# A change to a kernel

A Trainium2 kernel in Tile for eight cores. Each change is traced through the code before it is run; then its result is given, and at the end why.

## The inputs

From the reference program:

~~~python
D_MODEL = 1024
BATCH = 1
SEQ = 512
DEPTH = 2
D_FF = 4 * D_MODEL
EPS = 1e-6
NEG_BIG = -1e30
M_HEADS = 4
M_DIM = D_MODEL // 16
M_WIDTH = M_HEADS * M_DIM
M_CONV = 4
M_CHUNK = 128
A_HEADS = 4
A_DIM = D_MODEL // 16
A_WIDTH = A_HEADS * 2 * A_DIM
ROT_DIM = A_DIM // 4
ROPE_THETA = 500000.0
Q_BLOCK = 128
H_HEADS = 4
H_DK = D_MODEL // 16
H_DV = D_MODEL // 16
H_WIDTH = H_HEADS * H_DV
H_CHUNK = 64
D_MIX = M_WIDTH + A_WIDTH + H_WIDTH
M_COLS = 4 * M_WIDTH + 2 * M_HEADS
A_COLS = 3 * A_WIDTH
H_COLS = 4 * H_WIDTH
D_IN = M_COLS + A_COLS + H_COLS
kernel_name = 'hymba_style_mlstm_diffattn_hgrn2'
_drawn_inputs = setup_float32
def setup_float32(seed: int = 0) -> dict:
    key = jax.random.key(0)
    ks = jax.random.split(key, 20)
    f32 = jnp.float32
    nrm = lambda k, shp, s: jax.random.normal(k, shp, f32) * s
    f_bias = jnp.broadcast_to(jnp.linspace(3.0, 6.0, M_HEADS, dtype=f32), (DEPTH, M_HEADS))
    mlstm_gate_b = jnp.stack([nrm(ks[4], (DEPTH, M_HEADS), 0.1), f_bias + nrm(ks[5], (DEPTH, M_HEADS), 0.1)], axis=1)
    return {
        'x': jax.random.normal(ks[0], (BATCH, SEQ, D_MODEL), f32),
        'norm1_g': 1.0 + nrm(ks[1], (DEPTH, D_MODEL), 0.02),
        'w_in': nrm(ks[2], (DEPTH, D_MODEL, D_IN), D_MODEL ** -0.5),
        'mlstm_conv_w': nrm(ks[3], (DEPTH, M_CONV, 2 * M_WIDTH), M_CONV ** -0.5),
        'mlstm_gate_b': mlstm_gate_b,
        'mlstm_norm_g': 1.0 + nrm(ks[6], (DEPTH, M_DIM), 0.02),
        'diff_q_norm_g': 1.0 + nrm(ks[7], (DEPTH, A_DIM), 0.02),
        'diff_k_norm_g': 1.0 + nrm(ks[8], (DEPTH, A_DIM), 0.02),
        'diff_lambda': nrm(ks[9], (DEPTH, 4, A_DIM), 0.1),
        'diff_subln_g': 1.0 + nrm(ks[10], (DEPTH, 2 * A_DIM), 0.02),
        'hgrn_lb_param': nrm(ks[11], (DEPTH, H_HEADS * H_DK), 1.0),
        'hgrn_norm_g': 1.0 + nrm(ks[12], (DEPTH, H_DV), 0.02),
        'w_out': nrm(ks[13], (DEPTH, D_MIX, D_MODEL), D_MIX ** -0.5),
        'norm2_g': 1.0 + nrm(ks[14], (DEPTH, D_MODEL), 0.02),
        'w_up': nrm(ks[15], (DEPTH, D_MODEL, D_FF), D_MODEL ** -0.5),
        'w_down': nrm(ks[16], (DEPTH, D_FF, D_MODEL), D_FF ** -0.5),
    }
def setup_float32(seed=0):
    import zlib
    import numpy as np
    out = dict(_drawn_inputs(seed))
    spreads = {}
    factors = {'mlstm_norm_g': 8.0,
     'diff_q_norm_g': 4.968,
     'diff_k_norm_g': 4.705,
     'diff_subln_g': 4.471,
     'hgrn_lb_param': 3.101,
     'hgrn_norm_g': 8.0}
    for name, (base, spread) in spreads.items():
        noise = np.random.default_rng([zlib.crc32(name.encode()), seed]).standard_normal(out[name].shape)
        drawn = base * np.exp(spread * noise) if base else spread * noise
        out[name] = __import__('jax').numpy.asarray(drawn.astype(out[name].dtype))
    for name, factor in factors.items():
        out[name] = (out[name] * factor).astype(out[name].dtype)
    return out
def setup_inputs():
    return {k: jnp.asarray(v).astype(jnp.bfloat16) for k, v in setup_float32(0).items()}
~~~

## The kernel

This version passes the check below. Parts that the changes do not touch are left out, as marked.

~~~python
import math
import ml_dtypes
import numpy as np
import concourse.bass as bass
import concourse.tile as tile
from concourse import mybir
AF = mybir.ActivationFunctionType
ALU = mybir.AluOpType
AX = mybir.AxisListType
BF = mybir.dt.bfloat16
F32 = mybir.dt.float32
G8 = [list(range(8))]
T = 512
EPS = 1e-6
DBG = None
LEVELS = [64, 32, 16, 8, 4, 2, 1]
def input_shard_spec():
    c8 = ("core_a", "core_b", "hbm")
    return {
        "w_out": (None, None, c8),
        "w_up": (None, None, c8),
        "w_down": (None, c8, None),
    }
def _consts():
# ... lines 25 to 69 left out
    c["F"] = np.concatenate([np.eye(128), inc], axis=1).astype(np.float32)
    return c
def kernel(tc, ins, outs):
    nc = tc.nc
    C = _consts()
    pid = nc.partition_id()
    h4 = pid % 4
    def dump(name, ap):
        if DBG is not None:
            shp = list(ap.shape)
            d = nc.dram_tensor("dbg_" + name, shp, ap.dtype)
            DBG.append(("dbg_" + name, shp))
            nc.sync.dma_start(out=d[:] if len(shp) == 2 else d[:, :, :], in_=ap)
    with tc.tile_pool(name="sb", bufs=1) as sb, tc.tile_pool(name="wk", bufs=2) as wk, tc.tile_pool(
        name="ps", bufs=8, space=bass.MemoryType.PSUM
    ) as ps, tc.manual_schedule(engines={mybir.EngineType.PE, mybir.EngineType.SP}):
        nc.scalar.preload_act_table_set("natural_log_exp_and_others")
        def pt(name):
            return ps.tile([128, 512], F32, name=name, tag="b")
        def ptb(name):
            return ps.tile([128, 1024], BF, name=name, tag="b")
        V, S, PE, POOL = nc.vector, nc.scalar, nc.tensor, nc.gpsimd
        def warm(n, p):
            for _ in range(n):
                PE.matmul(p[:], cid[:], filler[:], start=True, stop=True)
        x_ap = ins["x"]
        xin = sb.tile([128, 4, 1024], BF, name="xin", tag="part")
        xo = sb.tile([128, 4, 128], BF, name="xo")
        cid = sb.tile([128, 128], BF, name="cid")
        spg = sb.tile([8, 128], BF, name="spg")
        spo = sb.tile([4, 128], BF, name="spo")
# ... lines 101 to 104 left out
        sp = sb.tile([16, 128], BF, name="sp")
        nc.vector.memset(sp[:], 0.0)
        rowp = sb.tile([1, 768], BF, name="rowp")
        nc.gpsimd.memset(rowp[:], 0.0)
        win = [sb.tile([128, 8, 514], BF, name=f"win{l}") for l in range(2)]
        wo = [sb.tile([128, 8, 128], BF, name=f"wo{l}") for l in range(2)]
        wu = [sb.tile([128, 8, 512], BF, name=f"wu{l}") for l in range(2)]
        wd = [sb.tile([128, 4, 1024], BF, name=f"wd{l}") for l in range(2)]
        cA = sb.tile([128, 384], BF, name="cA")
        cB = sb.tile([128, 17 * 128], BF, name="cB")
        cT = cB[:, 0:2048].bitcast(F32)
        trif = sb.tile([128, 128], F32, name="trif")
        cT_d = nc.inline_tensor(C["T"], name="c_T")
        cA_d = nc.inline_tensor(C["A"], name="c_A")
        cB_d = nc.inline_tensor(C["B"], name="c_B")
        cF_d = nc.inline_tensor(C["F"], name="c_F")
        def load_win(l):
            w = ins["w_in"][l].rearrange("(k p) c -> p k c", p=128)
            def piece(dst, base, stride, n):
                nc.sync.dma_start(out=win[l][:, :, dst : dst + n], in_=w[:, :, bass.ds(h4 * stride + base, n)])
            return piece
        def load_win_a(l):
            piece = load_win(l)
            for j in (1, 0, 2):
                piece(128 * j, 1032 + 512 * j, 128, 128)
        def load_win_b(l):
            piece = load_win(l)
            for dst, base in (
                (0, 0), (64, 256), (192, 2824), (256, 768), (320, 3336), (386, 512), (450, 3080),
            ):
                piece(dst, base, 64, 64)
            piece(384, 1024, 1, 1)
            piece(385, 1028, 1, 1)
            piece(128, 2568, 64, 64)
        def load_rest(l):
            woap = ins["w_out"][l]
            nc.sync.dma_start(out=wo[l][:, 0:4, :], in_=woap[256:768, :].rearrange("(s p) c -> p s c", p=128))
            nc.sync.dma_start(out=wo[l][0:64, 4:8, :], in_=woap[0:256, :].rearrange("(s p) c -> p s c", p=64))
            nc.sync.dma_start(out=wo[l][64:128, 4:8, :], in_=woap[768:1024, :].rearrange("(s p) c -> p s c", p=64))
            nc.sync.dma_start(out=wu[l][:], in_=ins["w_up"][l].rearrange("(k p) c -> p k c", p=128))
            nc.sync.dma_start(out=wd[l][:], in_=ins["w_down"][l].rearrange("(k p) c -> p k c", p=128))
# ... lines 146 to 186 left out
        ones = sb.tile([128, 128], BF, name="ones")
        V.memset(ones[:], 1.0)
        filler = sb.tile([128, 512], BF, name="filler")
        POOL.memset(filler[:], 1.0)
        onesf = sb.tile([128, 128], F32, name="onesf")
        V.memset(onesf[:], 1.0)
        epst = sb.tile([128, 1], F32, name="epst")
        V.memset(epst[:], EPS)
        nrow = sb.tile([1, 512], F32, name="nrow")
        POOL.memset(nrow[:], -1e30)
        scol = sb.tile([128, 1], F32, name="scol")
        V.memset(scol[0:64, :], 1.0)
        V.memset(scol[64:128, :], 0.125)
        zr = sb.tile([128, 4], F32, name="zr")
# ... lines 201 to 203 left out
        gcol = sb.tile([128, 12], F32, name="gcol")
        V.tensor_copy(gcol[:, 0:8], p[:, 0:8])
        identf = sb.tile([128, 128], F32, name="identf")
        V.tensor_copy(identf[:], cid[:])
        sst = sb.tile([128, 4], F32, name="sst0")
        def first_stats(bs):
            for b in bs:
                xsq = wk.tile([128, 1024], BF, name="xsq", tag="xsq", bufs=1)
                S.activation(xsq[:], xin[:, b, :], AF.Square, accum_out=sst[:, b : b + 1])
        def x_tiles(nm, extra=(2, 2)):
            return [
                sb.tile([128, 8, 128 + extra[h]], F32, name=f"x{nm}h{h}", tag=f"xall{h}", bufs=2) for h in range(2)
            ]
        def xtok(xa, k, b):
            return bf(xa[b // 2])[:, k, 128 * (b % 2) : 128 * (b % 2) + 128]
        def bf(t):
            return t[:].bitcast(BF)
        xall = x_tiles("0")
        xres = sb.tile([128, 512], F32, name="xres0")
        def first_res():
            p = ptb("xot")
            for b in range(4):
                PE.transpose(p[:, b * 128 : (b + 1) * 128], xo[:, b, :], cid[:])
            PE.transpose(p[:, 512:516], spo[:], cid[0:4, 0:4])
            V.tensor_copy(xres[:], p[:, 0:512])
            V.tensor_copy(gcol[:, 8:12], p[:, 512:516])
        def first_x(xlo=None):
            first_stats((0, 1))
            for k in range(8):
# ... lines 233 to 236 left out
                for h in range(2):
                    ph = p[:, 256 * h : 256 * h + 256]
                    xh = bf(xall[h])[:, k, 0:256]
                    if xlo is not None or k % 4 == 3:
                        S.activation(xh, ph, AF.Copy, scale=g)
                    else:
                        V.tensor_scalar(xh, ph, g, None, op0=ALU.mult)
                    if xlo is not None:
                        V.scalar_tensor_tensor(xlo[h][:, k, :], ph, g, xh, op0=ALU.mult, op1=ALU.subtract)
                if xlo is None and k == 3:
                    first_stats((2,))
            first_stats((2, 3) if xlo is not None else (3,))
        pc = sb.tile([128, 16], F32, name="pc")
        rb = sb.tile([128, 768], F32, name="rb")
        nlam = sb.tile([128, 2], F32, name="nlam")
        dg = sb.tile([128, 2, 4, 128], BF, name="dg")
        def small_cols():
            p = ptb("spt")
            PE.transpose(p[:, 0:16], sp[:], cid[0:16, 0:16])
            V.tensor_copy(pc[:], p[:, 0:16])
        def small_rows(n):
            for a in range(0, n, 512):
                m = min(512, n - a)
                p = pt("rbp")
                PE.matmul(p[:, 0:m], ones[0:1, :], rowp[:, a : a + m], start=True, stop=True)
                S.copy(rb[:, a : a + m], p[:, 0:m])
        def params_a():
# ... lines 264 to 266 left out
            lp = sb.tile([128, 4, 64], F32, name="lp")
            rl = rb[:, 0:512].rearrange("p (a two d) -> p a two d", two=2, d=64)
            POOL.tensor_tensor(lp[:], rl[:, :, 0, :], rl[:, :, 1, :], op=ALU.mult)
            ls = sb.tile([128, 4], F32, name="ls")
# ... lines 271 to 279 left out
        def lower_bound(p0, p1, shape, nm):
            mx = sb.tile(shape, F32, name=nm + "mx")
            e = [sb.tile(shape, F32, name=f"{nm}e{i}") for i in range(2)]
# ... lines 283 to 289 left out
            lb = sb.tile(shape, F32, name=nm + "lb")
            V.tensor_tensor(lb[:], e[1][:], mx[:], op=ALU.mult)
            return lb, e[0], mx
        def rstd_act(out, in_, scale, eps=True):
            if eps:
                S.activation(out, in_, AF.Ln, scale=scale, bias=epst[0 : in_.shape[0], :])
            else:
                S.activation(out, in_, AF.Ln, scale=scale)
            S.activation(out, out, AF.Exp, scale=-0.5)
        def rstd_into(r, ss, power, hs=slice(0, 4)):
            S.activation(r[:, hs], ss[:, hs], AF.Ln, scale=1.0 / 1024, bias=epst[:])
            S.activation(r[:, hs], r[:, hs], AF.Exp, scale=power)
        def token_rstd(ss, nm, power):
            r = sb.tile([128, 4], F32, name="tr" + nm, tag="tr")
            rstd_into(r, ss, power)
            return r
        def diag4(cols, nm):
            d = sb.tile([128, 4, 128], F32, name="d4" + nm, tag="d4")
            V.tensor_tensor(
                d[:], identf[:].unsqueeze(1).to_broadcast([128, 4, 128]),
                cols[:].unsqueeze(2).to_broadcast([128, 4, 128]), op=ALU.mult,
            )
            return d[:].rearrange("p b t -> p (b t)")
        def rank_sum(xh, ss, h):
            n = xh.shape[2] - 128
            V.tensor_reduce(
                ss[:, 2 * h + 2 - n : 2 * h + 2], xh[:, :, 128:].rearrange("p r b -> p b r"), axis=AX.X, op=ALU.add
            )
        def project(p, w, c0, xa, h, extra=None):
            hs = slice(256 * h, 256 * h + 256)
            for k in range(8):
                PE.matmul(p[:, hs], w[:, k, c0 : c0 + 128], bf(xa[h])[:, k, 0:256], start=k == 0, stop=extra is None and k == 7)
                if extra is not None:
                    PE.matmul(p[:, hs], w[:, k, c0 : c0 + 128], extra[h][:, k, :], start=False, stop=k == 7)
        def project_tok(w, xa, b):
            p = pt("ptok")
            for k in range(8):
                PE.matmul(p[:, 0:322], xtok(xa, k, b), w[:, k, 192:514], start=k == 0, stop=k == 7)
            return p
        def row_cast(p, cols, b0, n):
            r = wk.tile([128, 8], BF, name="rhl", tag="rhl")
            V.tensor_copy(r[:, 0:n], cols[:, b0 : b0 + n])
            V.tensor_tensor(r[:, 4 : 4 + n], cols[:, b0 : b0 + n], r[:, 0:n], op=ALU.subtract)
            for i in range(2):
                d = wk.tile([128, n, 128], BF, name="rd", tag=f"rd{i}")
                V.tensor_tensor(
                    d[:], cid[:].unsqueeze(1).to_broadcast([128, n, 128]),
                    r[:, 4 * i : 4 * i + n].unsqueeze(2).to_broadcast([128, n, 128]), op=ALU.mult,
                )
                PE.matmul(p, ones[:], d[:].rearrange("p b t -> p (b t)"), start=i == 0, stop=i == 1)
        def row_tile(nm):
            return sb.tile([128, 512], F32, name="rs" + nm, tag="rs")
        def row_rstd(rc, rs, h):
            p = pt("prs")
            row_cast(p[:, 0:256], rc, 2 * h, 2)
            S.copy(rs[:, 256 * h : 256 * h + 256], p[:, 0:256])
        def out_t(tok, mixT, h):
            p = ptb("mt")
            for j in range(2):
                PE.transpose(p[:, j * 128 : (j + 1) * 128], tok[:, 2 * h + j, :], cid[:])
            V.tensor_copy(mixT[:, 256 * h : 256 * h + 256], p[:, 0:256])
        def mixer_a(l, xa, sst, tok, mixT, sfx, pre=None):
            w = win[l]
            xlo = None
            if l == 0:
                xlo = [sb.tile([128, 8, 256], BF, name=f"xlo{h}", tag=f"gath{h}") for h in range(2)]
# ... lines 356 to 359 left out
            e4 = sb.tile([128, 4], F32, name="e4" + sfx, tag="Ae4")
            ed = sb.tile([128, 4, 128], F32, name="ed" + sfx, tag="d4")
            us = [wk.tile([128, 512], F32, name="qu", tag="f0", bufs=2) for j in range(2)]
            sqs = [wk.tile([128, 512], BF, name="qsq", tag="qsq", bufs=2) for j in range(2)]
            t1s = [wk.tile([128, 512], F32, name="t1", tag="f1", bufs=2) for j in range(2)]
            t2s = [wk.tile([128, 512], F32, name="t2", tag="f2", bufs=2) for j in range(2)]
            rk = wk.tile([128, 512], F32, name="qr", tag="f3", bufs=1)
            qf = sb.tile([128, 512], F32, name="qf" + sfx, tag="Aqf")
            kf = sb.tile([128, 512], F32, name="kf" + sfx, tag="Akf")
            qs = sb.tile([128, 4, 2], F32, name="qs" + sfx, tag="Aqs")
            v = sb.tile([128, 4, 128], BF, name="v" + sfx, tag="Av")
            pgs = []
            def gains():
                for j in range(2):
                    pgs.append(wk.tile([128, 128], F32, name="pg", tag="pg", bufs=2))
                    POOL.tensor_scalar(pgs[j][:], perm, g0[j], None, op0=ALU.mult)
            def norm_eps(b0, b1):
                bs, n = slice(b0, b1), b1 - b0
                V.tensor_scalar(e4[:, bs], sst[:, bs], EPS / 1024, EPS * EPS, op0=ALU.mult, op1=ALU.add)
                V.tensor_tensor(
                    ed[:, bs, :], identf[:].unsqueeze(1).to_broadcast([128, n, 128]),
                    e4[:, bs].unsqueeze(2).to_broadcast([128, n, 128]), op=ALU.mult,
                )
            def copies(b0, b1, pk, pq):
                ts = slice(128 * b0, 128 * b1)
                for j, p_ in ((1, pk), (0, pq)):
                    S.copy(us[j][:, ts], p_[:, ts])
                    S.activation(sqs[j][:, ts], us[j][:, ts], AF.Square)
            def rope(b0, b1):
                bs, ts, n = slice(b0, b1), slice(128 * b0, 128 * b1), b1 - b0
                if n == 4:
                    mk, mq, rots = pt("mk")[:], pt("mq"), [pt("rot0")[:], pt("rot1")[:]]
                else:
                    mq, rot = pt("mq"), pt("rot")
                    mk, mq, rots = mq[:, 0:256], mq[:, 256:264], [rot[:, 0:256], rot[:, 256:512]]
                PE.matmul(mk, onesf[:], ed[:, bs, :].rearrange("p b t -> p (b t)"), start=True, stop=False)
                PE.matmul(rots[1], pgs[1][:], us[1][:, ts], start=True, stop=True)
                PE.matmul(mk, bo, sqs[1][:, ts], start=False, stop=True)
                rstd_act(rk[:, ts], mk, 1.0, eps=False)
                PE.matmul(rots[0], pgs[0][:], us[0][:, ts], start=True, stop=True)
                for b in range(b0, b1):
                    PE.matmul(mq[:, 2 * (b - b0) : 2 * (b - b0) + 2], sqs[0][:, b * 128 : (b + 1) * 128], bo[:, 0:128:64], start=True, stop=True)
                V.tensor_tensor(
                    qs[:, bs, :], mq[:, 0 : 2 * n].rearrange("p (b c) -> p b c", c=2),
                    e4[:, bs].unsqueeze(2).to_broadcast([128, n, 2]), op=ALU.add,
                )
                rstd_act(qs[:, bs, :], qs[:, bs, :], 1.0, eps=False)
                for j in (1, 0):
                    t1, t2 = t1s[j], t2s[j]
                    V.scalar_tensor_tensor(t1[:, ts], us[j][:, ts], g0[j], cosT[:, ts], op0=ALU.mult, op1=ALU.mult)
                    V.tensor_tensor(t2[:, ts], rots[j], sinT[:, ts], op=ALU.mult)
                    V.tensor_tensor((qf, t1)[j][:, ts], t1[:, ts], t2[:, ts], op=ALU.add)
                    if j == 1:
                        V.tensor_tensor(kf[:, ts], t1[:, ts], rk[:, ts], op=ALU.mult)
            def project_v(b0, b1, pv):
                for b in range(b0, b1):
                    for k in range(8):
                        PE.matmul(
                            pv[:, b * 128 : (b + 1) * 128], xtok(xa, k, b), w[:, k, 256:384],
                            start=k == 0, stop=k == 7,
                        )
                for b in range(b0, b1):
                    S.activation(v[:, b, :], pv[:, b * 128 : (b + 1) * 128], AF.Copy, scale=rc[:, b : b + 1])
            low = []
            def scores(i, idle=0):
                n = (i + 1) * 128
                e = [wk.tile([128, 512 if i > 1 else 256], BF, name="e", tag=f"e{i // 2}", bufs=4) for c in range(2)]
                mx = wk.tile([128, 2], F32, name="mx", tag="mx", bufs=4)
                sm = wk.tile([128, 2], F32, name="sm", tag="sm", bufs=4)
                if i < 2:
                    if not low:
                        low.extend(pt("psc") for c in range(2))
                    s = [p[:, 128 * i : 128 * i + n] for p in low]
                else:
                    s = [pt("psc")[:, 0:n] for c in range(2)]
                for c in range(2):
                    warm(idle * (1 - c), low[0] if i < 2 else None)
                    cb = 64 * c
                    PE.matmul(s[c], qf[cb : cb + 64, i * 128 : n], kf[cb : cb + 64, 0:n], start=True, stop=False)
                    PE.matmul(s[c][:, i * 128 : n], cid[:], neg, start=False, stop=True)
                    V.tensor_reduce(mx[:, c : c + 1], s[c], axis=AX.X, op=ALU.max, negate=True)
                    V.tensor_tensor(mx[:, c : c + 1], mx[:, c : c + 1], qs[:, i, c : c + 1], op=ALU.mult)
                for c in range(2):
                    S.activation(
                        e[c][:, 0:n], s[c], AF.Exp, bias=mx[:, c : c + 1], scale=qs[:, i, c : c + 1], accum_out=sm[:, c : c + 1]
                    )
                return e, sm
            def weights(i, sm):
                V.reciprocal(sm[:], sm[:])
                dgs = wk.tile([128, 2, 128], BF, name="dgr", tag="dgr", bufs=3)
                V.tensor_scalar(dgs[:, 0, :], cid[:], sm[:, 0:1], None, op0=ALU.mult)
                V.tensor_scalar(dgs[:, 1, :], cid[:], sm[:, 1:2], nlam[:, l : l + 1], op0=ALU.mult, op1=ALU.mult)
                return dgs
            def values(i, es, sm, idle=0):
                n = (i + 1) * 128
# ... lines 455 to 461 left out
                at = wk.tile([128, 512], BF, name="at", tag="at")
                if i % 2 == 0:
                    S.copy(at[:, 0:n], ap_[:, 0:n])
                else:
                    V.tensor_copy(at[:, 0:n], ap_[:, 0:n])
                o = pt("po")
                for j in range(i + 1):
                    PE.matmul(o[:, 0:128], at[:, j * 128 : (j + 1) * 128], v[:, j, :], start=j == 0, stop=j == i)
                osq = wk.tile([128, 128], F32, name="osq", tag="f4")
                ss = wk.tile([128, 1], F32, name="ss", tag="ss")
                S.activation(osq[:], o[:, 0:128], AF.Square, accum_out=ss[:])
                rstd_act(ss[:], ss[:], 1.0 / 128)
                V.scalar_tensor_tensor(
                    tok[:, i, :], o[:, 0:128], ss[:], rb[:, 512 + 128 * l : 640 + 128 * l], op0=ALU.mult, op1=ALU.mult
                )
            if l == 0:
# ... lines 478 to 480 left out
                        project(p_, w, c0, xa, h, xlo)
                first_res()
                rc = sb.tile([128, 4], F32, name="rc0a", tag="rc")
                rstd_into(rc, sst, -0.5)
                norm_eps(0, 4)
                params_a()
                gains()
                copies(0, 4, pk, pq)
                rope(0, 4)
                project_v(0, 4, pt("pv"))
                sc1 = scores(1, 4)
                sc0 = scores(0)
            else:
                (pq, pk), rc, rs_in = pre
                gains()
                norm_eps(0, 2)
                copies(0, 2, pk, pq)
                rope(0, 2)
                pv = pt("pv")
                project_v(0, 2, pv)
                rs_in()
                rank_sum(xa[1], sst, 1)
                rstd_into(rc, sst, -0.5, slice(2, 4))
                norm_eps(2, 4)
                project(pk, w, 128, xa, 1)
                project(pq, w, 0, xa, 1)
                copies(2, 4, pk, pq)
                sc1 = scores(1)
                rope(2, 4)
                sc0 = scores(0)
                project_v(2, 4, pv)
            sc3 = scores(3)
            sc2 = scores(2)
            values(1, *sc1)
            values(0, *sc0)
            out_t(tok, mixT, 0)
            values(3, *sc3)
            values(2, *sc2)
        def mixer_b(l, xa, sst, tok, mixT, sfx, pre=None):
            w = win[l]
            cmask2 = cB[:, 1536:1920].rearrange("p (a t) -> p a t", a=12)
            negm = cB[:, 2048:2176]
            def st(shape, dt, nm, **kw):
                return sb.tile(shape, dt, name=nm + sfx, tag="B" + nm, **kw)
            G = st([128, 4, 130], F32, "G")
            L3 = st([128, 4, 64], F32, "L3")
            vh = st([128, 4, 2, 65], BF, "vh")
            gi = st([128, 4, 2], F32, "gi")
            AT = st([128, 2, 2, 128], BF, "AT")
            nrc = st([128, 4], F32, "nrc")
            ub = st([128, 516], BF, "ub")
            POOL.memset(vh[:, :, :, 64:65], 1.0)
            POOL.memset(ub[:, 0:3], 0.0)
            def tok_post(b, p):
                rcb = rc[:, b : b + 1]
                V.tensor_scalar(nrc[:, b : b + 1], rcb, -1.0, None, op0=ALU.mult)
                S.activation(L3[:, b, :], p[:, 0:64], AF.Exp, scale=nrc[:, b : b + 1])
                S.activation(G[:, b, :], p[:, 64:194], AF.Copy, scale=rcb)
            def tok_rest(b, p):
                S.activation(
                    vh[:, b, :, 0:64], p[:, 194:322].rearrange("p (a d) -> p a d", a=2), AF.Copy, scale=rc[:, b : b + 1]
                )
# ... lines 543 to 546 left out
            def forget(b0, b1):
                bs, n = slice(b0, b1), b1 - b0
                e = L3[:, bs, :]
                bh = lambda t: t[:].rearrange("p j h d -> p h j d")[:, b0 // 2 : b1 // 2]
                hj = lambda t: t.rearrange("p (h j) d -> p h j d", j=2)
                V.tensor_scalar(e, e, 1e17, None, op0=ALU.min)
                if l == 0:
                    S.activation(ld[:, bs, :], e, AF.Ln, bias=1.0)
                    V.tensor_scalar(bh(lh), hj(ld[:, bs, :]), -1.0, None, op0=ALU.mult)
                    for h in range(b0 // 2, b1 // 2):
                        V.scalar_tensor_tensor(
                            ll[:, :, h, :], ld[:, 2 * h : 2 * h + 2, :], -1.0, lh[:, :, h, :], op0=ALU.mult, op1=ALU.subtract
                        )
                else:
                    V.tensor_tensor(l2[:, bs, :], e, lbr[0][:].unsqueeze(1).to_broadcast([128, n, 64]), op=ALU.mult)
                    S.activation(e, e, AF.Ln, bias=1.0)
# ... lines 563 to 575 left out
            def gates(b0, b1):
                bs, n = slice(b0, b1), b1 - b0
                V.tensor_tensor(gi[:, bs, :], G[:, bs, 128:130], gb.unsqueeze(1).to_broadcast([128, n, 2]), op=ALU.add)
                fx = gi[:, bs, 1]
                V.scalar_tensor_tensor(ax[:, bs], fx, -1.0, fx, op0=ALU.mult, op1=ALU.max)
                S.activation(ax[:, bs], ax[:, bs], AF.Exp, scale=-1.0)
                S.activation(ax[:, bs], ax[:, bs], AF.Ln, bias=1.0)
                V.scalar_tensor_tensor(lfm[:, bs], fx, 0.0, ax[:, bs], op0=ALU.min, op1=ALU.subtract)
                c0 = max(b0, 1)
                V.tensor_tensor_scan(
                    lfc[:, c0:b1], lfm[:, c0 - 1 : b1 - 1], zr[:, c0:b1], lfc[:, c0 - 1 : c0], op0=ALU.add, op1=ALU.add
                )
            def gate_sum(b0, b1):
                bs = slice(b0, b1)
                pF = pt("pF")
                PE.matmul(pF[:, bs], trif[:], lfm[:, bs], start=True, stop=False)
                PE.matmul(pF[:, bs], onesf[:], lfc[:, bs], start=False, stop=True)
                V.tensor_copy(Fc[:, bs], pF[:, bs])
                V.tensor_tensor(gc[:, bs], gi[:, bs, 0], Fc[:, bs], op=ALU.subtract)
                V.tensor_scalar(gk[:, bs], gc[:, bs], -math.log(32.0), None, op0=ALU.add)
            def gate_max(b0, b1):
                pr = pt("pr")
                for b in range(b0, b1):
                    PE.transpose(pr[0:1, 128 * b : 128 * b + 128], gc[:, b : b + 1], identf[:])
                ts = slice(128 * b0, 128 * b1)
                V.tensor_tensor_scan(
                    mrow[:, ts], pr[0:1, ts], nrow[:, ts], 0.0 if b0 == 0 else mrow[:, 128 * b0 - 1 : 128 * b0], op0=ALU.max, op1=ALU.max
                )
            xqf = wk.tile([128, 2, 256], F32, name="xqf", tag="f2", bufs=2)
            def hgrn_in(h):
                ts = slice(256 * h, 256 * h + 256)
                for a in range(2):
                    ps_ = slice(64 * a, 64 * a + 64)
                    V.tensor_tensor(xqf[64 * h : 64 * h + 64, a, :], pqf[ps_, ts], rs[ps_, ts], op=ALU.mult)
            def conv_in(h):
                V.tensor_tensor(
                    ub[:, 3 + 256 * h : 259 + 256 * h], pm[:, 256 * h : 256 * h + 256], rs[:, 256 * h : 256 * h + 256], op=ALU.mult
                )
            def conv(h):
                for j in range(4):
                    PE.matmul(
                        pcv[:, 256 * h : 256 * h + 256], dg[:, l, j, :], ub[:, j + 256 * h : j + 256 * h + 256], start=j == 0, stop=j == 3
                    )
            sgo = st([128, 4, 64], F32, "sgo")
            sgg = st([128, 4, 64], F32, "sgg")
            def out_gates():
                th = st([128, 4, 128], F32, "th")
                S.activation(th[:], G[:, :, 0:128], AF.Tanh, scale=0.5)
                V.scalar_tensor_tensor(
                    sgo[:], th[:, :, 0:64], 1.0, rb[:, 64 * l : 64 * l + 64].unsqueeze(1).to_broadcast([128, 4, 64]), op0=ALU.add, op1=ALU.mult
                )
                V.scalar_tensor_tensor(sgg[:], th[:, :, 64:128], 1.0, xg[:], op0=ALU.add, op1=ALU.mult)
            if l == 0:
# ... lines 629 to 632 left out
                rc = sb.tile([128, 4], F32, name="rc0b", tag="rc")
                rstd_into(rc, sst, -0.5)
                rs = row_tile("0")
                for h in range(2):
# ... lines 637 to 659 left out
                first_res()
            else:
                (pm, pqf), rc, x_in = pre
                rs = row_tile("1")
                row_rstd(rc, rs, 0)
                ptoks = [project_tok(w, xa, b) for b in range(2)]
                x_in()
                conv_in(0)
                hgrn_in(0)
                tok_post(0, ptoks[0])
                tok_rest(0, ptoks[0])
                tok_post(1, ptoks[1])
                rank_sum(xa[1], sst, 1)
                rstd_into(rc, sst, -0.5, slice(2, 4))
                tok_rest(1, ptoks[1])
                forget(0, 2)
# ... lines 676 to 700 left out
            tc_ = wk.tile([128, 512], F32, name="tc", tag="f1", bufs=2)
# ... lines 702 to 705 left out
                hgrn_in(0)
            hgrn_in(1)
            tq = wk.tile([128, 2, 256], F32, name="tq", tag="f2", bufs=2)
            S.activation(tq[:], xqf[:], AF.Tanh, scale=0.5)
            q2 = st([128, 256], BF, "q2")
            k2 = st([128, 256], BF, "k2")
            V.scalar_tensor_tensor(kb[:], tc_[64:128, :], 1.0, pcv[64:128, :], op0=ALU.add, op1=ALU.mult)
            V.scalar_tensor_tensor(qk[:], tc_[0:64, :], 1.0, pcv[0:64, :], op0=ALU.add, op1=ALU.mult)
            V.scalar_tensor_tensor(q2[:], tq[:, 0, :], 1.0, xqf[:, 0, :], op0=ALU.add, op1=ALU.mult)
            if l == 0:
                V.tensor_scalar(k2[:], tq[:, 1, :], -0.25, 0.25, op0=ALU.mult, op1=ALU.add)
            else:
                V.tensor_scalar(k2[:], tq[:, 1, :], omc[1], omc[0], op0=ALU.mult, op1=ALU.add)
            E = st([128, 2, 8, 128], BF, "E")
            EC = st([128, 256], BF, "EC")
            def decay(j):
                ea, eb = pt("ea"), pt("eb")
                cols_b = 512 if j == 0 else 1024
                for dst, co in ((ea, 0), (eb, cols_b)):
                    for t_ in (lh, ll):
                        PE.matmul(
                            dst[:], t_[:, j, :, :].rearrange("p h d -> p (h d)"), cB[:, co : co + 512], start=t_ is lh, stop=t_ is ll
                        )
                S.activation(E[:, j, 0:4, :], ea[:].rearrange("p (a t) -> p a t", a=4), AF.Exp)
                S.activation(E[:, j, 4:8, :], eb[:].rearrange("p (a t) -> p a t", a=4), AF.Exp)
            W = []
            def weight(j):
                w_ = sb.tile([128, (4 - j) * 128], F32, name=f"W{j}" + sfx, tag=("rs2", "act", "BW2", "BW3")[j])
                S.activation(w_[:], spot[j], AF.Exp, scale=-1.0, bias=gk[:, j : j + 1])
                W.append(w_)
            Ps = []
            def scores(j):
                n = (4 - j) * 128
                s = pt("pS")
                PE.matmul(s[:, 0:n], kb[:, 128 * j : 128 * j + 128], qk[:, 128 * j :], start=True, stop=True)
                P = st([128, 512], BF, f"P{j}")
                V.tensor_tensor(P[:, 0:n], s[:, 0:n], W[j][:], op=ALU.mult)
                Ps.append(P)
            decay(0)
            ec = pt("ec")
            SUF, INC = cB[:, 896:1024], cB[:, 1408:1536]
            for h, j, mats in (
                (0, 0, ((0, SUF), (1, ones[:]))),
                (0, 1, ((1, SUF),)),
                (1, 0, ((2, INC),)),
                (1, 1, ((3, INC), (2, ones[:]))),
            ):
                hs = slice(64 * h, 64 * h + 64)
                terms = [(t_, c, m) for c, m in mats for t_ in (lh, ll)]
                for n, (t_, c, m) in enumerate(terms):
                    PE.matmul(
                        ec[hs, j * 128 : j * 128 + 128], t_[:, c % 2, c // 2, :], m, start=n == 0, stop=n == len(terms) - 1
                    )
            S.activation(EC[:], ec[:, 0:256], AF.Exp)
            gate_max(0 if l == 0 else 2, 4)
            decay(1)
            out_gates()
            pM = [pt(f"pM{i}") for i in range(3)]
            spot = [pM[0][:, 0:512], pM[1][:, 0:384], pM[2][:, 0:256], pM[1][:, 384:512]]
            for j in range(4):
                PE.matmul(spot[j], ones[0:1, :], mrow[:, 128 * j :], start=True, stop=False)
                PE.matmul(spot[j][:, 0:128], cid[:], negm, start=False, stop=True)
            pmc = pt("pmc")
            for b in range(4):
                PE.matmul(pmc[:, b : b + 1], mrow[:, 128 * b : 128 * b + 128], ones[0:1, 0:1], start=True, stop=True)
            enm = st([128, 4], F32, "enm")
            V.tensor_tensor(enm[:], pmc[:, 0:4], Fc[:], op=ALU.add)
# ... lines 773 to 778 left out
            X = st([128, 2, 8, 128], BF, "X")
            qv = q2[:].rearrange("p (j t) -> p j t", j=2)
            kv = k2[:].rearrange("p (j t) -> p j t", j=2)
            for li, m in enumerate(LEVELS):
                eng = POOL if m in (16, 2) else V
                for side, src in ((0, kv), (1, qv)):
                    sl = lambda a: a.rearrange("p j (b s m) -> p j b s m", s=2, m=m)[:, :, :, side, :]
                    eng.tensor_tensor(sl(X[:, :, li, :]), sl(E[:, :, li, :]), sl(src), op=ALU.mult)
            V.tensor_tensor(X[:, 0, 7, :], E[:, 0, 7, :], kv[:, 0, :], op=ALU.mult)
            V.tensor_tensor(X[:, 1, 7, :], E[:, 1, 7, :], qv[:, 1, :], op=ALU.mult)
            XC = st([64, 256], BF, "XC")
            XQ = st([64, 256], BF, "XQ")
            V.tensor_tensor(XC[:], EC[0:64, :], k2[0:64, :], op=ALU.mult)
            V.tensor_tensor(XQ[:], EC[64:128, :], q2[64:128, :], op=ALU.mult)
            def intra(h):
# ... lines 794 to 797 left out
                for j in range(2):
                    PE.matmul(pav[0:64, j, 64:128], X[hs, j, 0, 0:64], X[hs, j, 0, 64:128], start=True, stop=True)
                    for b in (0, 64):
                        PE.matmul(
                            pav[b : b + 32, j, b + 32 : b + 64], X[hs, j, 1, b : b + 32], X[hs, j, 1, b + 32 : b + 64],
                            start=True, stop=True,
                        )
                    for li in range(6):
                        for b in range(0, 128, 32):
                            bs = slice(b, b + 32)
                            if li < 5:
                                a_, b_ = X[hs, j, 2 + li, bs], X[hs, j, 2 + li, bs]
                            else:
                                a_, b_ = kv[hs, j, bs], qv[hs, j, bs]
                            PE.matmul(pdv[bs, j, li, :], a_, b_, start=True, stop=True)
                md = wk.tile([128, 2, 6, 32], BF, name="md", tag="f5", bufs=2)
                V.tensor_tensor(
# ... lines 815 to 817 left out
                cd = wk.tile([128, 2, 32], F32, name="cd", tag="f6", bufs=2)
                V.tensor_reduce(cd[:], md[:].rearrange("p j a t -> p j t a"), axis=AX.X, op=ALU.add)
                for a in range(4):
                    bs = slice(32 * a, 32 * a + 32)
                    (POOL if a % 2 else V).tensor_copy(AT[bs, h, :, bs], cd[bs, :, :])
                S.copy(AT[0:64, h, :, 64:128], pav[0:64, :, 64:128])
                S.copy(AT[0:32, h, :, 32:64], pav[0:32, :, 32:64])
                S.copy(AT[64:96, h, :, 96:128], pav[64:96, :, 96:128])
            OB = st([128, 6, 128], BF, "OB")
            def inter(h):
                hs = slice(64 * h, 64 * h + 64)
                pb = pt("pB")
                PE.matmul(pb[:, 0:128], X[hs, 0, 7, :], X[hs, 1, 7, :], start=True, stop=True)
                S.copy(OB[:, h, :], pb[:, 0:128])
            def cross():
                pb2 = pt("pB2")
                for s in range(2):
                    PE.matmul(pb2[:, 256 * s : 256 * s + 256], XC[:, 128 * s : 128 * s + 128], XQ[:], start=True, stop=True)
                S.copy(OB[:, 2:6, :], pb2[:].rearrange("p (a t) -> p a t", a=4))
            off = {1: [(0, 0)], 2: [(2, 0), (4, 1)], 3: [(1, 2), (3, 0), (5, 1)]}
            def output(h):
# ... lines 839 to 849 left out
                for j in range(2):
                    b = 2 * h + j
                    V.scalar_tensor_tensor(
                        tok[:, b, 64:128], ho[:, 64 * j : 64 * j + 64], ss[:, 1, b : b + 1], sgg[:, b, :], op0=ALU.mult, op1=ALU.mult
                    )
            mo = pt("mo")
# ... lines 856 to 859 left out
            osq = sb.tile([128, 2, 4, 64], F32, name="osq" + sfx, tag="d4")
# ... lines 861 to 871 left out
            cross()
            hm = st([128, 4, 64], F32, "hm")
            rstd_act(ss[:, 0, :], ss[:, 0, :], 1.0 / 64, eps=False)
            for b in range(4):
                S.activation(hm[:, b, :], mv[:, b, 0:64], AF.Copy, scale=ss[:, 0, b : b + 1])
            for h in range(2):
                bs = slice(2 * h, 2 * h + 2)
                POOL.tensor_tensor(tok[:, bs, 0:64], hm[:, bs, :], sgo[:, bs, :], op=ALU.mult)
            intra(1)
            output(0)
            out_t(tok, mixT, 0)
            output(1)
        def gather(cc, sem, dst, src):
            return cc.remote_dma_broadcast_einops(dst[:], src, remote_sem=sem, repeat="R p f -> S p R f")
        def squares(p, xr, b0):
            sq = wk.tile([128, 256], BF, name="sq", tag="sq")
            S.activation(sq[:], xr, AF.Square)
            for b in range(2):
                PE.matmul(p[:, b0 + b : b0 + b + 1], sq[:, b * 128 : (b + 1) * 128], ones[:, 0:1], start=True, stop=True)
        def send_x(cc, sem, xr, gain, dst, nm, h):
            xb = sb.tile([128, 130], F32, name=f"xb{nm}{h}", tag=f"xb{h}")
            p = pt("pss")
            squares(p, xr, 0)
            V.tensor_scalar(bf(xb)[:, 0:256], xr, gain, None, op0=ALU.mult)
            V.tensor_copy(xb[:, 128:130], p[:, 0:2])
            return gather(cc, sem, dst, xb[:])
        lbr, omc = [], []
        pre = None
        for l in range(2):
            mixT = sb.tile([128, 512], BF, name=f"mixT{l}", tag="mixT")
            xg2 = sb.tile([128, 512], F32, name=f"xg2{l}", tag="part")
            tok = sb.tile([128, 4, 128], BF, name=f"tok{l}", tag="tok")
            def arm_a():
                mixer_a(l, xall, sst, tok, mixT, f"A{l}", pre)
                if l == 0:
                    load_win_a(1)
            def arm_b():
                with tc.manual_schedule(
                    engines={mybir.EngineType.PE, mybir.EngineType.SP, mybir.EngineType.Activation}
                ):
                    mixer_b(l, xall, sst, tok, mixT, f"B{l}", pre)
                if l == 0:
                    load_win_b(1)
                    lbr.append(lower_bound(rb[:, 256:320], rb[:, 320:384], [128, 64], "lbr")[0])
                    _, e_, r_ = lower_bound(pc[:, 8:9], pc[:, 9:10], [128, 1], "lbc")
                    om = sb.tile([128, 2], F32, name="om")
                    for i, c in ((0, 0.25), (1, -0.25)):
                        V.scalar_tensor_tensor(om[:, i : i + 1], e_[:], c, r_[:], op0=ALU.mult, op1=ALU.mult)
                        omc.append(om[:, i : i + 1])
            with tc.If(pid >= 4) as cmp:
                arm_b()
            with cmp.Else():
                arm_a()
            if l == 0:
                load_rest(1)
            HS = [slice(0, 256), slice(256, 512)]
            xres2 = sb.tile([128, 512], F32, name=f"xres2{l}", tag="xres2")
            POOL.tensor_scalar(xg2[:], xres[:], gcol[:, 8 + l : 9 + l], None, op0=ALU.mult)
            mixall = [sb.tile([128, 8, 256], BF, name=f"mixall{l}{h}", tag=f"gath{h}") for h in range(2)]
            x2 = x_tiles(f"m{l}", (0, 4))
            ss2 = sb.tile([128, 4], F32, name=f"ss2{l}", tag="ss2")
            act = sb.tile([128, 4, 512], BF, name=f"act{l}", tag="act")
            part = sb.tile([128, 2, 8, 256], BF, name=f"part{l}", tag="part")
            def up(h, between=lambda m: None):
                if h == 1:
                    rank_sum(x2[1], ss2, 1)
                for m in range(4):
                    between(m)
                    p = pt("pup")
                    for k in range(8):
                        PE.matmul(
                            p[:, 0:256], wu[l][:, k, 128 * m : 128 * m + 128], bf(x2[h])[:, k, 0:256], start=k == 0, stop=k == 7
                        )
                    r = wk.tile([128, 256], BF, name="r", tag="r")
                    S.activation(r[:], p[:, 0:256], AF.Relu)
                    V.tensor_tensor(act[:, m, HS[h]], r[:], r[:], op=ALU.mult)
            with tc.collective(replica_groups=G8, shared_outs=[t[:] for t in mixall + x2], sems=4) as cc:
                s_ = cc.sems
                def w_out(h, inc):
                    cc.wait_inc(s_[h], inc, acquire=[mixall[h][:]])
                    p = pt("pwo")
                    for k in range(8):
                        PE.matmul(p[:, 0:256], wo[l][:, k, :], mixall[h][:, k, :], start=k == 0, stop=k == 7)
                    xb = sb.tile([128, 128 + 4 * h], F32, name=f"xb{l}{h}", tag=f"xb{h}")
                    V.scalar_tensor_tensor(
                        bf(xb)[:, 0:256], p[:, 0:256], gcol[:, 8 + l : 9 + l], xg2[:, HS[h]], op0=ALU.mult, op1=ALU.add
                    )
                    V.tensor_tensor(xres2[:, HS[h]], p[:, 0:256], xres[:, HS[h]], op=ALU.add)
                    return xb
                xb0 = w_out(0, gather(cc, s_[0], mixall[0], mixT[:, HS[0]]))
                incx = [gather(cc, s_[2], x2[0], xb0[:])]
                out_t(tok, mixT, 1)
                inc1 = gather(cc, s_[1], mixall[1], mixT[:, HS[1]])
                warm(7, pt("idle"))
                cc.wait_inc(s_[2], incx[0], acquire=[x2[0][:]])
                state = []
                def second_half(m):
                    if m == 1:
                        state.append(w_out(1, inc1))
                    elif m == 2:
                        xb = state[0]
                        p = pt("pss")
                        for h in range(2):
                            squares(p, xres2[:, HS[h]], 2 * h)
                        V.tensor_copy(xb[:, 128:132], p[:, 0:4])
                        incx.append(gather(cc, s_[3], x2[1], xb[:]))
                up(0, second_half)
                cc.wait_inc(s_[3], incx[1], acquire=[x2[1][:]])
            dump(f"x1{l}", xres2[:])
            def down(h, between=None):
                for m in range(8):
# ... lines 983 to 985 left out
                    for k in range(4):
                        PE.matmul(
                            p[:, 0:256], wd[l][:, k, 128 * m : 128 * m + 128], act[:, k, HS[h]], start=k == 0, stop=k == 3
                        )
                    if m % 2 == 0:
                        V.tensor_copy(part[:, h, m, :], p[:, 0:256])
                    else:
                        S.copy(part[:, h, m, :], p[:, 0:256])
            def reduce(h, out):
                p = pt("psum")
                for k in range(8):
                    PE.matmul(p[:, 0:256], cid[:], prt[h][:, k, :], start=k == 0, stop=k == 7)
                y = wk.tile([128, 256], F32, name="y", tag="y")
                V.tensor_tensor(y[:], p[:, 0:256], rs2[:, HS[h]], op=ALU.mult)
                V.tensor_tensor(out, y[:], xres2[:, HS[h]], op=ALU.add)
            prt = [sb.tile([128, 8, 256], BF, name=f"prt{l}{h}", tag=f"gath{h}") for h in range(2)]
            if l == 0:
                xres = sb.tile([128, 512], F32, name=f"xresn{l}", tag="xresn")
                xall = x_tiles(f"n{l}")
                sst = sb.tile([128, 4], F32, name="sst1")
                dsts = xall
            else:
                fin = [
                    bf(t).rearrange("p r f -> p (r f)")[:, 0:2048].rearrange("p (b d) -> p b d", b=2) for t in x_tiles("fin")
                ]
                dsts = fin
            with tc.collective(replica_groups=G8, shared_outs=[t[:] for t in prt] + [t[:] if l == 0 else t for t in dsts], sems=4) as cc:
                s_ = cc.sems
                def exchange(h):
                    return cc.remote_dma_broadcast_einops(prt[h][:], part[:, h, :, :], remote_sem=s_[h], rearrange="R p S f -> S p R f")
                incf = {}
                def finish(h):
                    if l == 0:
                        reduce(h, xres[:, HS[h]])
                        def send():
                            incf[h] = send_x(cc, s_[2 + h], xres[:, HS[h]], gcol[:, 11:12], xall[h], f"c{l}", h)
                        return send
                    xb = sb.tile([128, 256], BF, name=f"xf{h}", tag=f"xb{h}")
                    reduce(h, xb[:])
                    def send():
                        p = ptb("pfin")
                        for b in range(2):
                            PE.transpose(p[:, b * 128 : (b + 1) * 128], xb[:, b * 128 : (b + 1) * 128], cid[:])
                        fo = sb.tile([128, 2, 128], BF, name=f"fo{h}")
                        V.tensor_copy(fo[:], p[:, 0:256].rearrange("p (b d) -> p b d", b=2))
                        incf[h] = cc.remote_dma_broadcast_einops(
                            fin[h], fo[:], remote_sem=s_[2 + h], repeat="R p b d -> S p b (R d)"
                        )
                    return send
                def first_half():
                    rank_sum(xall[0], sst, 0)
                    rc = sb.tile([128, 4], F32, name="rc1", tag="rc")
                    rstd_into(rc, sst, -0.5, slice(0, 2))
                    pf = [pt("pre0"), pt("pre1")]
                    for i in range(2):
                        project(pf[i], win[1], 128 * i, xall, 0)
                    return pf, rc
                down(0)
                inc0 = exchange(0)
                up(1)
                prs = pt("prs2")
                row_cast(prs[:], token_rstd(ss2, f"m{l}", -1.0), 0, 4)
                rs2 = sb.tile([128, 512], F32, name=f"rs2{l}", tag="rs2")
                S.copy(rs2[:], prs[:])
                cc.wait_inc(s_[0], inc0, acquire=[prt[0][:]])
                down(1, finish(0))
                inc1 = exchange(1)
                cc.wait_inc(s_[2], incf[0], acquire=[dsts[0][:] if l == 0 else dsts[0]])
                if l == 0:
                    pre = first_half()
                else:
                    nc.sync.dma_start(out=outs[0][0, 0:256, :].rearrange("(b p) d -> p b d", p=128), in_=fin[0])
                cc.wait_inc(s_[1], inc1, acquire=[prt[1][:]])
                finish(1)()
                def x_in():
                    cc.wait_inc(s_[3], incf[1], acquire=[dsts[1][:] if l == 0 else dsts[1]])
                if l == 0:
                    pre = (*pre, x_in)
                else:
                    x_in()
            if l == 0:
                dump(f"x2{l}", xres[:])
            else:
                nc.sync.dma_start(out=outs[0][0, 256:512, :].rearrange("(b p) d -> p b d", p=128), in_=fin[1])
~~~

## The check

Each version is built for the chip and then run in the instruction-level simulator with its race detector on. The run must end, and the outputs must be finite and agree with the reference within bounds. A version can fail by a data race, a semaphore race, a deadlock, NaN or inf, wrong values, a read of memory that it has not written, or a refusal by the build. The simulator fills memory that was never written with NaN and refuses most reads of bytes that still belong to an earlier tile. Tile gives a tile its slot at its first write; tiles of one tag take their slots in the order in which the code first writes them, while other ready work may be reordered; a deadlock over slots is found when the kernel is built.

## Change 1, to the kernel above

~~~diff
--- before.py
+++ after.py
@@ -505,8 +505,8 @@
                 project(pk, w, 128, xa, 1)
                 project(pq, w, 0, xa, 1)
                 copies(2, 4, pk, pq)
+                rope(2, 4)
                 sc1 = scores(1)
-                rope(2, 4)
                 sc0 = scores(0)
                 project_v(2, 4, pv)
             sc3 = scores(3)
@@ -730,7 +730,7 @@
                 S.activation(E[:, j, 4:8, :], eb[:].rearrange("p (a t) -> p a t", a=4), AF.Exp)
             W = []
             def weight(j):
-                w_ = sb.tile([128, (4 - j) * 128], F32, name=f"W{j}" + sfx, tag=("rs2", "act", "BW2", "BW3")[j])
+                w_ = sb.tile([128, (4 - j) * 128], F32, name=f"W{j}" + sfx, tag=("Aqf", "act", "BW2", "BW3")[j])
                 S.activation(w_[:], spot[j], AF.Exp, scale=-1.0, bias=gk[:, j : j + 1])
                 W.append(w_)
             Ps = []
@@ -896,16 +896,16 @@
             V.tensor_copy(xb[:, 128:130], p[:, 0:2])
             return gather(cc, sem, dst, xb[:])
         lbr, omc = [], []
-        pre = None
-        for l in range(2):
+        def mixers(l, before=lambda first: None):
+            tok = sb.tile([128, 4, 128], BF, name=f"tok{l}", tag="tok")
             mixT = sb.tile([128, 512], BF, name=f"mixT{l}", tag="mixT")
             xg2 = sb.tile([128, 512], F32, name=f"xg2{l}", tag="part")
-            tok = sb.tile([128, 4, 128], BF, name=f"tok{l}", tag="tok")
             def arm_a():
-                mixer_a(l, xall, sst, tok, mixT, f"A{l}", pre)
+                mixer_a(l, xall, sst, tok, mixT, f"A{l}", before(False))
                 if l == 0:
                     load_win_a(1)
             def arm_b():
+                pre = before(True)
                 with tc.manual_schedule(
                     engines={mybir.EngineType.PE, mybir.EngineType.SP, mybir.EngineType.Activation}
                 ):
@@ -922,7 +922,10 @@
                 arm_b()
             with cmp.Else():
                 arm_a()
+            return tok, mixT, xg2
+        for l in range(2):
             if l == 0:
+                tok, mixT, xg2 = mixers(0)
                 load_rest(1)
             HS = [slice(0, 256), slice(256, 512)]
             xres2 = sb.tile([128, 512], F32, name=f"xres2{l}", tag="xres2")
@@ -1052,17 +1055,19 @@
                 inc1 = exchange(1)
                 cc.wait_inc(s_[2], incf[0], acquire=[dsts[0][:] if l == 0 else dsts[0]])
                 if l == 0:
-                    pre = first_half()
+                    def x_in():
+                        cc.wait_inc(s_[3], incf[1], acquire=[xall[1][:]])
+                    def last_half(first):
+                        cc.wait_inc(s_[1], inc1, acquire=[prt[1][:]])
+                        pre = first_half() if first else None
+                        finish(1)()
+                        return (*(pre or first_half()), x_in)
+                    tok, mixT, xg2 = mixers(1, last_half)
                 else:
                     nc.sync.dma_start(out=outs[0][0, 0:256, :].rearrange("(b p) d -> p b d", p=128), in_=fin[0])
-                cc.wait_inc(s_[1], inc1, acquire=[prt[1][:]])
-                finish(1)()
-                def x_in():
-                    cc.wait_inc(s_[3], incf[1], acquire=[dsts[1][:] if l == 0 else dsts[1]])
-                if l == 0:
-                    pre = (*pre, x_in)
-                else:
-                    x_in()
+                    cc.wait_inc(s_[1], inc1, acquire=[prt[1][:]])
+                    finish(1)()
+                    cc.wait_inc(s_[3], incf[1], acquire=[dsts[1]])
             if l == 0:
                 dump(f"x2{l}", xres[:])
             else:
~~~

### Trace

1. The hunks in order.
- Layer 1 of `mixer_a`: `rope(2, 4)` goes in front of `scores(1)`. Touches `qf`, `kf`, `qs`, and PSUM tag "b" (8 slots).
- `weight(0)`: W0 of [128, 512] F32 moves from tag "rs2" to tag "Aqf".
- The `If`/`Else` is wrapped in `mixers(l, before)`, which also makes `tok`, `mixT`, `xg2`. `arm_a` passes `before(False)` and `arm_b` passes `before(True)` as `pre`.
- The loop head calls `mixers(0)` for l = 0 only.
- The end of layer 0: `mixers(1, last_half)` now runs inside the second collective. The wait on `s_[1]`, `first_half()`, `finish(1)()` with its broadcast on `s_[3]`, and `x_in` all run in both arms. Layer 1 keeps straight-line code.

2. Rope and scores. `scores(1)` reads `qf[.., 128:256]` and `kf[.., 0:256]`, both written by `rope(0, 2)`. `rope(2, 4)` writes columns 256:512 and `qs[:, 2:4]`. No operand of either feeds the other, so the values do not depend on their order. The inputs of `rope(2, 4)` are `us` and `sqs` from `copies(2, 4)`, still in front, and `ed`, `e4` from `norm_eps(2, 4)`, also in front.

3. Can PE order deadlock over PSUM there? Live tiles at `rope(2, 4)`: pq, pk until `copies(2, 4)` has read them, `pv`, then `mq` and `rot`: five. `scores(1)` then writes the two tiles of `low`: seven at the most. `scores(0)` reuses `low`. The later `scores(3)` and `scores(2)` need four slots; by then pq, pk, mq and rot have had all their readers issued, and `project_v(2, 4, pv)` reads `pv` out on ACT before. None of those readers waits for a later PE instruction, so the slots come free. Closed.

4. W0 in "Aqf". Who else has that tag? Only `qf` in `mixer_a`, [128, 512] F32, the same 2048 bytes per partition, so no growth. First writes in code order: W0B0 in the If, qfA0 in the Else, W0B1, qfA1. Each is read only in its own arm: W0 by `scores(j)` of `mixer_b`, `qf` by `scores(i)` of `mixer_a`. "d4" already crosses the arms the same way with `ed` and `osq`, so the pattern needs no tile of one arm to stay alive in the other.

5. Why "rs2" matters now: `reduce(1, …)` reads `rs2[:, HS[1]]` in both arms, and the read in the Else comes after arm_b's W0 in code order. W0 in that slot would have needed rs20 released before its last reader. With "Aqf" the slot "rs2" holds only rs20 and rs21; rs21 is written in layer 1 after both arms. The "act" slot for W1: act0 is read last in `down(1, …)`, before `mixers(1)`. Closed.

6. Names under Python's binding. `mixers` takes `l` as its parameter, while `finish`, `first_half` and `send` see the loop's `l`, which is 0 during the call. `xall` and `sst` are looked up at call time, after `xall = x_tiles(f"n{l}")` and `sst = ... "sst1"`, so layer 1 gets the new tiles. For l = 0 the default `before` returns None, and both mixers ignore `pre`. In `arm_b`, `pre = before(True)` is local and is the name passed to `mixer_b`.

7. Shape of `pre`. `first_half()` returns `(pf, rc)`, a non-empty tuple. Arm b: `pre` true, result `(pf, rc, x_in)`. Arm a: `pre` None, so `finish(1)()` and then `first_half()`. The unpacking `(pq, pk), rc, rs_in = pre` and `(pm, pqf), rc, x_in = pre` both fit three entries.

8. Written before read in each arm. `sst[:, 0:2]`: `rank_sum(xall[0], sst, 0)` in `first_half`, before `norm_eps(0, 2)`. `xall[0]` is acquired by the wait on `s_[2]` before the `If`. `rc[:, 0:2]` comes from `rstd_into`. `sst[:, 2:4]` comes from `rank_sum(xa[1], sst, 1)`, after `rs_in()` or `x_in()`. `xres[:, HS[1]]` is written by `finish(1)` in whichever arm runs, and `xg2` and the next `w_out` read it after the `If`. sst1 is now first written inside an arm and again in the other; `tok` and `mixT` already have that form, so neither arm relies on a write by the other.

9. Semaphore `s_[1]`: `inc1 = exchange(1)` is issued before the `If`, and each arm traces one `cc.wait_inc(s_[1], inc1, ...)` while a core runs one. Are two traced waits counted twice? The kernel before the change traced `x_in`, a `wait_inc` on `s_[3]`, in both arms with one `incf[1]`, and ran to the end. Two traced waits therefore do not make the second arm expect double.

10. Semaphore `s_[3]`: the send is now traced twice, `incf[1] = send_x(...)`. Arm b's `x_in` reads `incf[1]` while arm b is traced; arm a overwrites it first and reads its own. At run time every core runs exactly one arm, so each makes one broadcast into `xall[1]`, and each receiver gets eight contributions whether the sender has pid < 4 or not. How the builder forms the value returned for a broadcast in an arm is not printed; nothing printed makes it cumulative over arms.

11. Could a circular wait between cores arise? Arm b: wait `s_[1]`, projections, `finish(1)`, send, then `x_in` inside `mixer_b`. Arm a: wait `s_[1]`, `finish(1)`, send, `first_half`, later `rs_in`. The exchange on `s_[1]` was sent by all before branching. Each send depends on `s_[1]`, in arm b also on `s_[2]` through the projections in front of it on PE, whose sends were made before branching too, and precedes that core's wait on `s_[3]` in code order. No cycle.

12. Does the remote write land in live bytes? `xall[1]` and `prt[1]` are shared outs of the collective entered before the `If`. The next users of "gath0" and "gath1", `mixall` of layer 1, are shared outs of a later collective, coded after both arms' reads of `prt[1]`. The mixers of layer 1 use no "gath" tag (`xlo` is for l = 0). `send_x` uses "xb1", one tile per arm, read by its own gather; the next xb1 tile is `w_out(1, …)` in layer 1.

13. PSUM in arm b at the start: pre0, pre1, then psum and pss, which DVE reads out inside `finish(1)`; then prs and two ptok. At most seven if nothing had drained. Arm a: psum, pss, pre0, pre1, then mq, rot, pv: seven, with the first two drained. No PE matmul waits on a slot whose reader lies behind it.

14. `xg2` of layer 1 has tag "part" and is first written after the `If`; part0's last reader, `exchange(1)`, is before it, and part1 follows. Swapping `tok` and `mixT` involves two different tags. In layer 1's tail the waits on `s_[1]` and `s_[3]` keep their order, and `fin[1]` goes to the output after the second.

15. Forecast. No printed line gives a missing write, a shared slot out of order or an unmet wait. The riskiest new access is the broadcast into `xall[1]` from inside the two arms; it is closed by one send per executed arm and by `incf[1]` being read in the arm that set it. The residual doubt is the builder's treatment of a remote send under `tc.If`. A pass is forecast.

Verdict before the run: it passes the check (chance of passing: 75 in 100).

### Result

The version passed the check.

## Why change 1 passed

A near version deadlocked:

~~~text
concourse.bass_interp.DeadlockException: Deadlock detected!
Tile W0B1_1873 (needed by I-1874, InstActivation from kernel.py::734) is waiting for a slot of tag 'rs2' of pool 'sb' (bufs=1); all of that tag's slots are held by rs20_1498.
If the tiles on a line above must be live at the same time, raise bufs= for their tag or give some of them another tag.
Core 0, ins I-1878, InstTensorTensor from kernel.py::742 deadlocked waiting for instruction I-1874, InstActivation from kernel.py::734 to complete in instruction I-1878
Core 0, ins I-1880, InstActivation from kernel.py::734 deadlocked waiting for instruction I-1874, InstActivation from kernel.py::734 to start in instruction I-1880
[cut]
~~~

From that version to this one:

~~~diff
--- before.py
+++ after.py
@@ -731,5 +731,5 @@
             W = []
             def weight(j):
-                w_ = sb.tile([128, (4 - j) * 128], F32, name=f"W{j}" + sfx, tag=("rs2", "act", "BW2", "BW3")[j])
+                w_ = sb.tile([128, (4 - j) * 128], F32, name=f"W{j}" + sfx, tag=("Aqf", "act", "BW2", "BW3")[j])
                 S.activation(w_[:], spot[j], AF.Exp, scale=-1.0, bias=gk[:, j : j + 1])
                 W.append(w_)
~~~

The weakest place is slot reuse in the new arms. `finish(1)()` is now traced in both, and its `reduce` reads `rs2[:, HS[1]]`. In code order arm b writes W0 first, and arm a's read of rs20 follows in the `Else`. A tile's slot is released after all its accessors, so with W0 on tag "rs2" and one slot, W0 waits for a reader that comes later in the code. The near version shows this: `W0B1_1873` waits for a slot of 'rs2' "held by rs20_1498". The message names the holder but not the late reader; of the printed reads of rs20 only arm a's `reduce` follows W0 in code order, since arm b's own is traced before W0.

The tuple beginning with `"Aqf"` removes the conflict. The other user of that tag is `qf`, 2048 bytes per partition like W0, and each of the two is read only in its own arm. Before the change, `finish(1)()` stood in front of the layer-1 `If`, so rs20 had no reader left when W0 came.

The declarations are sound too. `cc.wait_inc` executes nothing by default and gates accesses to its acquired buffers, and arms may announce counts separately. Each core runs one arm and sends once into `xall[1]`. The rule on release is Tile's, and the message shows only which tile holds the slot; the rules on arms come from the tools' source.

On a chip. No chip run of this version is shown, and a pass in the simulator leaves that open.

The trace in hindsight. The forecast was right. Step 5 decided it: it foresaw that W0 on "rs2" "would have needed rs20 released before its last reader", which is the near version's deadlock, and step 4 closed the replacement at 2048 bytes with arm-local readers. Steps 9 and 10 leaned on the earlier kernel and on "nothing printed makes it cumulative"; the rule that arms may announce their own totals supplies the ground. That rule and the pass settle step 15's doubt about a remote send under `tc.If` for this checker. Step 11's order holds although the waits hold no engine, because reads of the acquired buffers still wait for the count.

To carry over. When work is moved into both arms of an `If`, check for each tile written before the `If` that it reads whether either arm writes a later tile of the same single-slot tag.
